# A change to a kernel

A Trainium2 kernel in raw Bass. Each change is traced through the code before it is run; then its result is given, and at the end why.

## The inputs

From the reference program:

~~~python
D_MODEL = 1024
BATCH = 1
SEQ = 512
DEPTH = 1
HEAD_DIM = 64
SB_WIDTH = D_MODEL // 2
N_HEADS_SB = SB_WIDTH // HEAD_DIM
DSA_WIDTH = D_MODEL // 2
N_HEADS_DSA = DSA_WIDTH // HEAD_DIM
KV_DIM = HEAD_DIM
IDX_HEADS = 8
IDX_DIM = 64
INDEX_TOPK_MAX = 256
BLOCK_Q = 128
REL_BUCKETS = 32
REL_MAX_DIST = 128
N_EXPERTS = 16
N_GROUPS = 4
EXPERTS_PER_GROUP = N_EXPERTS // N_GROUPS
TOP_K = 2
D_EXPERT = D_MODEL // 2
N_MOD = 6
EPS = 1e-6
IN_SIZES = [SB_WIDTH, SB_WIDTH, SB_WIDTH,
            DSA_WIDTH, KV_DIM, KV_DIM,
            IDX_HEADS * IDX_DIM, IDX_DIM, IDX_HEADS,
            D_MODEL, D_MODEL]
N_IN = int(sum(IN_SIZES))
IN_OFFSETS = [int(o) for o in np.cumsum(IN_SIZES)[:-1]]
kernel_name = "hybrid_stickbreak_dsa_grouped_moe_adaln"
_drawn_inputs = setup_inputs
def setup_inputs(seed: int = 0) -> dict:
    key = jax.random.key(seed)
    ks = jax.random.split(key, 20)
    f32 = jnp.float32
    nrm = lambda k, shape, s: jax.random.normal(k, shape, f32) * s
    return {
        "x": nrm(ks[0], (BATCH, SEQ, D_MODEL), 1.0),
        "c": nrm(ks[1], (BATCH, D_MODEL), 1.0),
        "w_ada": nrm(ks[2], (DEPTH, D_MODEL, N_MOD * D_MODEL), 0.5 * D_MODEL ** -0.5),
        "b_ada": nrm(ks[3], (DEPTH, N_MOD * D_MODEL), 0.02),
        "norm1_g": 1.0 + nrm(ks[4], (DEPTH, D_MODEL), 0.02),
        "w_in": nrm(ks[5], (DEPTH, D_MODEL, N_IN), D_MODEL ** -0.5),
        "q_norm_g": 1.0 + nrm(ks[6], (DEPTH, HEAD_DIM), 0.02),
        "k_norm_g": 1.0 + nrm(ks[7], (DEPTH, KV_DIM), 0.02),
        "rel_bias": nrm(ks[8], (REL_BUCKETS, N_HEADS_DSA), 0.5),
        "w_o_a": nrm(ks[9], (DEPTH, SB_WIDTH, D_MODEL), SB_WIDTH ** -0.5),
        "w_o_b": nrm(ks[10], (DEPTH, DSA_WIDTH, D_MODEL), DSA_WIDTH ** -0.5),
        "w_out": nrm(ks[11], (DEPTH, D_MODEL, D_MODEL), D_MODEL ** -0.5),
        "norm2_g": 1.0 + nrm(ks[12], (DEPTH, D_MODEL), 0.02),
        "router_w": nrm(ks[13], (D_MODEL, N_EXPERTS), D_MODEL ** -0.5),
        "router_b": nrm(ks[14], (N_EXPERTS,), 0.01),
        "w_gate": nrm(ks[15], (DEPTH, N_EXPERTS, D_MODEL, D_EXPERT), D_MODEL ** -0.5),
        "w_up": nrm(ks[16], (DEPTH, N_EXPERTS, D_MODEL, D_EXPERT), D_MODEL ** -0.5),
        "w_down": nrm(ks[17], (DEPTH, N_EXPERTS, D_EXPERT, D_MODEL), D_EXPERT ** -0.5),
    }
def setup_inputs(seed=0):
    import zlib
    import numpy as np
    out = dict(_drawn_inputs(seed))
    spreads = {}
    factors = {'norm1_g': 5.329,
     'q_norm_g': 8.0,
     'k_norm_g': 8.0,
     'rel_bias': 3.441,
     'norm2_g': 3.106,
     'router_b': 3.045}
    for name, (base, spread) in spreads.items():
        noise = np.random.default_rng([zlib.crc32(name.encode()), seed]).standard_normal(out[name].shape)
        drawn = base * np.exp(spread * noise) if base else spread * noise
        out[name] = __import__('jax').numpy.asarray(drawn.astype(out[name].dtype))
    for name, factor in factors.items():
        out[name] = (out[name] * factor).astype(out[name].dtype)
    return out
~~~

## The kernel

This version passes the check below. Parts that the changes do not touch are left out, as marked.

~~~python
from contextlib import ExitStack
import numpy as np
import concourse.bass as bass
from concourse import mybir
F32 = mybir.dt.float32
F32R = mybir.dt.float32r
BF16 = mybir.dt.bfloat16
I32 = mybir.dt.int32
ALU = mybir.AluOpType
ACT = mybir.ActivationFunctionType
AX = mybir.AxisListType
P = 128
D = 1024
S = 512
KD = D // P
NT = S // P
# ... lines 17 to 20 left out
N_EXP = 16
# ... lines 22 to 45 left out
EC = 6
# ... lines 47 to 56 left out
def hybrid_layer(nc, x, c, w_ada, b_ada, norm1_g, w_in, q_norm_g, k_norm_g, rel_bias, w_o_a, w_o_b,
                 w_out, norm2_g, router_w, router_b, w_gate, w_up, w_down, onehot, out):
    mod_d = nc.dram_tensor("mod_scratch", [2, 1, 2 * D], F32, kind="Internal").ap()
# ... lines 60 to 62 left out
    def at(name, shape, dt, kb):
        assert BASE + kb * 1024 + int(np.prod(shape[1:])) * (2 if dt == BF16 else 4) <= 229368
        return nc.alloc_sbuf_tensor_at(name, [P] + shape, dt, offset=BASE + int(kb * 1024))
# ... lines 66 to 72 left out
    hn = at("hn", [NT, D], F32, 128)
    xres = at("xres", [NT, D], F32, 112)
# ... lines 75 to 117 left out
    r_pr = at("r_pr", [NG, EPG], F32, 173.25)
    r_gs = at("r_gs", [NT, GROUPS], F32, 173.5)
    r_best = at("r_best", [NT, GROUPS], F32, 173.5625)
    r_tot = at("r_tot", [NT], F32, 173.625)
# ... lines 122 to 128 stand in the diff
    silu = at("silu", [F_EXP], F32, 178)
    hidT_hi = at("hidT_hi", [4, P], F32R, 180)
    hidT_lo = at("hidT_lo", [4, P], F32R, 198)
    gate2 = at("gate2", [D], F32, 174)
# ... lines 133 to 136 left out
    small = [202.0]
    def tiny(name, shape, dt=F32):
        kb = small[0]
        n = int(np.prod(shape)) * (2 if dt == BF16 else 4)
        small[0] = kb + (n + 31) // 32 * 32 / 1024
        return at(name, shape, dt, kb)
    ident = tiny("ident", [P])
    ones = tiny("ones", [P])
    slot_t = at("slot_t", [NT, N_EXP, 4], F32R, small[0])
    negones = tiny("negones", [P])
# ... lines 147 to 154 stand in the diff
    neg_gt = tiny("neg_gt", [P], BF16)
    iota = tiny("iota", [P])
    c_col = tiny("c_col", [KD])
    sc_col = tiny("sc_col", [KD])
# ... lines 159 to 165 left out
    st = tiny("st", [NT, 10])
# ... lines 167 to 173 left out
    slot_tok = tiny("slot_tok", [N_EXP], I32)
    with ExitStack() as ctx:
        psum = ctx.enter_context(nc.psum_tensor("ps", [P, 8, 512], F32))
        ps = [psum[:, i, :] for i in range(8)]
        zt = [psum[:, 0:2, :], psum[:, 2:4, :]]
        sd = psum[:, 5:7, :]
        def sem(name):
            return ctx.enter_context(nc.semaphore(name))
# ... lines 182 to 218 left out
        N_EARLY = len(chunks)
# ... lines 220 to 224 left out
        mixed, rest = chunks[:N_EARLY], ada_list
        for ch, n in zip(chunks[N_EARLY:], (0, 0, 4, 4, 3, 5, 0, 0)):
            mixed += rest[:n] + [ch]
            rest = rest[n:]
# ... lines 229 to 235 left out
        for half in range(2):
# ... lines 237 to 239 left out
        for half in range(2):
# ... lines 241 to 261 left out
        raw_in = [sem(f"raw_in{i}") for i in range(RAW + 2)]
        chunk_split = sem("chunk_split")
        hi_ready = sem("hi_ready")
        w_used = sem("w_used")
        ld_x = [sem(f"ld_x_tile{i}") for i in range(NT)]
        ld_c, ld_bg, ld_small, ld_rel = (sem(n) for n in ("ld_c", "ld_bias_gain", "ld_small", "ld_rel"))
        ld_toepA, ld_toepB, ld_x2, ld_g1, ld_r2, ld_g2 = (
            sem(n) for n in ("ld_toepA", "ld_toepB", "ld_x2", "ld_gate1", "ld_rows2", "ld_gate2"))
        ld_bada = {part: sem(f"ld_bada{part}") for part in (1, 2)}
        gate_ps, gate_sb, gate_sig = sem("gates_ps"), sem("gates_sb"), sem("gates_sig")
        st_bias, st_mod, st_out = sem("st_bias"), sem("st_mod"), sem("st_out")
        const_ready = sem("const_ready")
        pool_chain = sem("pool_chain")
        dve_chain = sem("dve_chain")
        act_chain = sem("act_chain")
        sc_ready = sem("sc_ready")
        bias_ps, bias_sb = sem("bias_ps"), sem("bias_sb")
        seg_ready = sem("seg_ready")
        evac = [sem("evac_low"), sem("evac_high")]
        early_ok, bg_ps, bg_sb = sem("early_constants"), sem("bias_gain_ps"), sem("bias_gain_sb")
        h_ss, h_sd, h_rows, xT_ps, xT_sb, hT_hi, hT_sp = (
            sem(n) for n in ("h_ss", "h_sd", "h_rows", "xT_ps", "xT_sb", "hT_hi", "hT_sp"))
        mod1_ps, mod1_sb, h_full = (sem(n) for n in ("mod1_ps", "mod1_sb", "h_full"))
        qk_var, qk_sd, qk_norm = sem("qk_var"), sem("qk_sd"), sem("qk_norm")
        z_ps, z_soft, sp_ready, s_ps, a_ready = (
            sem(n) for n in ("z_ps", "z_soft", "sp_ready", "s_ps", "a_ready"))
        oa_ps, oa_hi, oa_sp = sem("oa_ps"), sem("oa_hi"), sem("oa_sp")
        side_ps, side_sb = sem("side_ps"), sem("side_sb")
        score_ok, score_cut = sem("score_ok"), sem("score_cut")
        mask_ready = sem("mask_ready")
        l_ps, l_sb, p_exp, p_norm, pT_ps, pT_sb = (
            sem(n) for n in ("l_ps", "l_sb", "p_exp", "p_norm", "pT_ps", "pT_sb"))
        ob_ps, ob_hi, ob_sp = sem("ob_ps"), sem("ob_hi"), sem("ob_sp")
        merged_ok, m_hi, m_sp = sem("merged_ok"), sem("m_hi"), sem("m_sp")
        x1_ready, h2_ss, h2_base, h2_sd, h2_rs, h2_rows, st_rows = (
            sem(n) for n in ("x1_ready", "h2_ss", "h2_base", "h2_sd", "h2_rs", "h2_rows", "st_rows"))
# ... lines 298 to 310 stand in the diff
                ("ka", 1, True), ("ada2", 1, None), ("qi", 0, True), ("va", 1, False)]
        for half in range(2):
            SEGS += [(f"oa{half}", 0, True), (f"ob{half}", 1, True)]
        SEGS += [("wo0", 0, False), ("wo1", 1, False)]
        seg_at = {name: n for n, (name, _, _) in enumerate(SEGS)}
        def seg_done(name, m):
            return 4 * seg_at[name] + m + 1
        def half_before(name):
            half = SEGS[seg_at[name]][1]
# ... lines 320 to 351 left out
        def _(sp):
            sp.dma_start(c_col[:, :], c[0].rearrange("(k p) -> p k", p=P),
                         allow_slow_non_contiguous=True).then_inc(ld_c, 16)
            def load(n):
# ... lines 356 to 359 left out
                for a, b, src in pieces:
                    sp.dma_start(cols(raw[r], a, b, nk), src).then_inc(raw_in[r], 16)
# ... lines 362 to 372 left out
            def stage_loads(X, e, b, first_):
                z0 = 0 if first_ else 10 - 6 * b
# ... lines 375 to 413 left out
        def _(pool):
# ... lines 415 to 445 left out
            pool.dma_start(qkg[:, 0:DH], q_norm_g.partition_broadcast(P).rearrange("p a d -> p (a d)")).then_inc(ld_small, 16)
            pool.dma_start(qkg[:, DH:2 * DH], k_norm_g.partition_broadcast(P).rearrange("p a d -> p (a d)")).then_inc(ld_small, 16)
            pool.dma_start(rw[:, :, :], router_w.rearrange("(k p) e -> p k e", p=P)).then_inc(ld_small, 16)
            pool.dma_start(rb[:, :], router_b.partition_broadcast(P)).then_inc(ld_small, 16)
            pool.wait_ge(hT_sp, 4)
            for part in (1, 2):
                link(pool.memset(acc[part % 2][:, :], 0.0))
                pool.dma_start(acc[part % 2][0:1, :], b_ada[:, part * 2 * D:(part + 1) * 2 * D]).then_inc(ld_bada[part], 16)
# ... lines 454 to 459 left out
            pool.dma_start(mod_d[0], modrow[0:1, :]).then_inc(st_mod, 16)
            pool.wait_ge(evac[1], half_before("ada2") + 4)
            pool.dma_start(mod_d[1], modrow[0:1, :]).then_inc(st_mod, 16)
# ... lines 463 to 474 left out
            pool.wait_ge(st_mod, 32)
            pool.dma_start(xres[:, :, :], x[0].rearrange("(t p) d -> p t d", p=P)).then_inc(ld_x2, 16)
            pool.dma_start(gate1[:, :], mod_d[0][:, 0:D].partition_broadcast(P).rearrange("p a d -> p (a d)")).then_inc(ld_g1, 16)
            pool.wait_ge(ob_ps, 2 * NT)
# ... lines 479 to 484 stand in the diff
                pool.dma_start(ov[:, tt], xres[:, tt]).then_inc(st_x1, 16)
                pool.wait_ge(h2_rows, tt + 1)
                pool.dma_start(rows_d.rearrange("(t p) d -> p t d", p=P)[:, tt], hn[:, tt]).then_inc(st_rows, 16)
            pool.wait_ge(r_ps, NT)
            pool.dma_start(gate2[:, :], mod_d[1][:, D:2 * D].partition_broadcast(P).rearrange("p a d -> p (a d)")).then_inc(ld_g2, 16)
            pool.wait_ge(st_x1, 16 * NT)
            def scatter(X):
                pool.wait_ge(y_sb, 2 * X + 2)
                if X:
                    pool.wait_ge(scat, 16 * X)
# ... lines 495 to 506 stand in the diff
                for X in range(X0, X0 + N_EXP, 2):
                    if X > X0:
                        scatter(X - 2)
                    if X + 2 < X0 + N_EXP:
                        fetch(X + 2)
                        fetch(X + 3)
                    if X > X0:
                        scatter(X - 1)
                scatter(X0 + N_EXP - 2)
                scatter(X0 + N_EXP - 1)
# ... lines 517 to 520 left out
            with pool.If(more > 0):
                for p in range(1, PASSES):
                    expert_pass(p * N_EXP)
                pool.wait_ge(scat, 16 * PASSES * N_EXP)
            pool.wait_ge(scat, 16 * N_EXP)
        @block.tensor
        def _(pe):
# ... lines 528 to 536 left out
            def seg(name, X, between=None):
# ... lines 538 to 541 left out
                for ci, n in enumerate(raws):
# ... lines 543 to 545 left out
                    for m in range(4):
                        for k in range(4):
                            kk = 4 * ci + k
# ... lines 549 to 702 left out
            def gates_to(end):
                while n_fill[0] < min(end, 128):
                    t = n_fill[0]
                    n_fill[0] += 1
                    b, kk = t // 8, t % 8
# ... lines 708 to 748 left out
            def turn(p):
# ... lines 750 to 810 left out
            def logit_bias():
# ... lines 812 to 816 left out
            def router(tt, k0=0, k1=KD):
# ... lines 818 to 822 left out
                elif k0 == 0:
                    pe.wait_ge(x1T_act, 4)
                    pe.wait_ge(x1_ready, 5)
# ... lines 826 to 834 left out
            def out_cols(m, ci, k0, k1):
                split_ready(wo1[ci])
                for k in range(k0, k1):
                    kk = 4 * ci + k
                    last = three(bank("wo1", m)[:, :], tuple(x_[:, kk, P * m:P * m + P] for x_ in H),
                                 wpart(w_of[wo1[ci]], k, 0, 512), kk == 0, kk == KD - 1)
                if k1 == 4:
                    if ci:
                        last.then_inc(seg_ready, 1)
# ... lines 844 to 871 left out
                      stop=False, skip_group_check=True)
            for tt in range(NT):
                last = pe.matmul(pos[:, N_EXP * (tt + 1):].rearrange("p (t e) -> p t e", e=N_EXP), ones[:, :],
# ... lines 875 to 904 stand in the diff
                for k in range(4):
                    kk = 4 * (cc % 2) + k
                    m = three(ps[cc // 2][:, :], (hgT_hi[:, b, kk, :], hgT_lo[:, b, kk, :]),
# ... lines 908 to 918 stand in the diff
                        for k in range(2):
                            f = 2 * h + k
                            a = D * k + 512 * n
                            m = three(ps[5 + n][:, :], (hidT_hi[:, f, :], hidT_lo[:, f, :]),
                                      (e_hi[s_][:, a:a + 512], e_lo[s_][:, a:a + 512]), f == 0, f == 3)
                    m.then_inc(e_used, 1)
            def turn_hid(X):
                pe.wait_ge(hid_ok, X + 1)
                for f in range(4):
                    t = pe.transpose(ps[4][:, P * f:P * f + P], silu[:, P * f:P * f + P], ident[:, :])
                t.then_inc(hidT_ps, 1)
            def stage(X, e, b, first_, last_, more_=True):
# ... lines 931 to 960 stand in the diff
                    stage(X0 + q * 2, q * 2, 0, False, False)
# ... lines 962 to 974 stand in the diff
            n_chain = [0]
            def link(ins):
                n_chain[0] += 1
# ... lines 978 to 992 left out
            for tt in range(NT):
                act.wait_ge(ld_x[tt], 16)
                act.activation(junk1[tt % 2][:, :], xres[:, tt, :], ACT.Square, accum_out=st[:, tt, 0:1]).then_inc(h_ss, 1)
                act.wait_ge(h_ss, tt + 1)
                act.activation(st[:, tt, 1:2], st[:, tt, 0:1], ACT.Sqrt, bias=epsc[:, 0:1], scale=1.0 / D).then_inc(h_sd, 1)
            raws = [n for n in range(N_RAW) if n in w_of]
            todo = iter(raws)
            def x_copy(k, src):
                act.activation(xT[:, k, :], ps[src][:, :], ACT.Copy).then_inc(xT_sb, 1)
            def h_high(u):
                act.wait_ge(mod1_sb, u + 1)
                for k in PARTS[u]:
                    src = xT[:, k, :] if k else ps[0][:, :]
                    if k:
                        act.wait_ge(xT_sb, KD - 1)
                    act.activation(hfull[:, k % 4, :], src, ACT.Identity, bias=mod1[:, 0, k:k + 1],
                                   scale=mod1[:, 1, k:k + 1]).then_inc(h_full, 1)
                    act.wait_ge(h_full, k + 1)
                    act.activation(act_hi[:, k, :], hfull[:, k % 4, :], ACT.Copy).then_inc(hT_hi, 1)
# ... lines 1012 to 1025 left out
            def seg_copy(name, dst, scale=1.0):
                half = SEGS[seg_at[name]][1]
# ... lines 1028 to 1129 left out
            def exps(p):
# ... lines 1131 to 1133 left out
                for r in range(2):
                    c_ = 2 * (p % 2) + r
                    act.activation(lrow[p % 2][:, r, 0:w], lrow[p % 2][:, r, 0:w], ACT.Exp, scale=-1.0,
                                   bias=nmax[:, c_:c_ + 1],
# ... lines 1138 to 1149 left out
            def ob_high(n):
                i, g = n // 2, n % 2
                act.wait_ge(ob_ps, n + 1)
                act.activation(obT[0][:, 2 * g:2 * g + 2, P * i:P * i + P],
                               ps[6][:, 0:2 * P].rearrange("p (e s) -> p e s", e=2), ACT.Copy).then_inc(ob_hi, 1)
# ... lines 1155 to 1175 left out
            def merge_high(k):
                act.wait_ge(merged_ok, k + 1)
                act.wait_ge(gate_ps, 16)
                act.activation(act_hi[:, k, :], g_a[:, k, :], ACT.Copy).then_inc(m_hi, 1)
# ... lines 1180 to 1186 left out
            def square(half, tt):
                n = 4 * half + tt
                act.wait_ge(x1_ready, n + 1)
                if n:
                    act.wait_ge(h2_ss, n)
                act.activation(junk[:, :], xres[:, tt, 512 * half:512 * half + 512], ACT.Square,
                               accum_out=st[:, tt, 2 + half:3 + half]).then_inc(h2_ss, 1)
            def deviation(tt):
                act.wait_ge(h2_ss, NT + tt + 1)
                act.wait_ge(h2_base, 1)
                act.activation(st[:, tt, 5:6], st[:, tt, 3:4], ACT.Sqrt, bias=st[:, tt, 4:5], scale=1.0 / D
                               ).then_inc(h2_sd, 1)
            def x1_copy(half, tt):
                n = 4 * half + tt
                act.wait_ge(x1T_ps, n + 1)
                if half and tt >= 2:
# ... lines 1203 to 1211 stand in the diff
                if not isinstance(z, int) or z >= E_SPL:
                    act.wait_ge(e_used, z - E_SPL + 1)
                elif z < 3:
                    act.wait_ge(*used[N_W - 3 + z])
                else:
                    act.wait_ge(h2_rows, NT)
                    act.wait_ge(r_ps, NT)
                    act.wait_ge(st_x1, 16 * NT)
                act.activation(e_hi[s_][:, :], e_raw[r][:, :], ACT.Copy).then_inc(e_top, 1)
# ... lines 1221 to 1223 left out
            high_e(0, 0, 1)
            for tt in range(NT):
                x1_copy(0, tt)
            for tt in range(NT - 1):
# ... lines 1228 to 1256 stand in the diff
                nz, nz0 = EC * X + 4, 4 + 6 * b
                high_e(z + 3, z0 + 3, Y + 1)
                if not first_:
                    high_e(z + 4, z0 + 4, Y + 1)
                act.wait_ge(e_used, z + 2)
                if not isinstance(X, int) or X >= 1:
                    act.wait_ge(hidT_ps, X)
                act.activation(silu[:, :], ps[0][:, :], ACT.Silu).then_inc(silu_ok, 1)
# ... lines 1265 to 1290 stand in the diff
                    stage(X0 + q * 2, Y0 + q, 0, False, False)
                    stage(X0 + q * 2 + 1, Y0 + q, 1, False, False)
                stage(X0 + N_EXP - 2, Y0 + N_EXP // 2 - 1, 0, False, False)
                stage(X0 + N_EXP - 1, Y0 + N_EXP // 2 - 1, 1, False, True)
            expert_pass(0, 0)
# ... lines 1296 to 1302 left out
        def _(dve):
# ... lines 1304 to 1308 left out
            def low(n):
# ... lines 1310 to 1314 left out
                dve.tensor_tensor(lo, r, hi.bitcast(F32), ALU.subtract).then_inc(chunk_split, 1)
            def ada_step(n):
# ... lines 1317 to 1322 left out
                dve.scalar_tensor_tensor(out=a, in0=raw[raw_slot[n]][:, :], scalar=sc_col[:, k:k + 1], in1=a,
                                         op0=ALU.mult, op1=ALU.add).then_inc(chunk_split, 1)
# ... lines 1325 to 1332 left out
            for tt in range(NT):
                dve.wait_ge(h_sd, tt + 1)
                link(dve.reciprocal(st[:, tt, 1:2], st[:, tt, 1:2]))
                dve.tensor_scalar(xres[:, tt, :], xres[:, tt, :], st[:, tt, 1:2], None, ALU.mult).then_inc(h_rows, 1)
# ... lines 1337 to 1530 left out
            def gated(name):
                half, k = int(name[2]), {"a": 0, "b": 1}[name[1]]
                dve.wait_ge(gate_sig, 2 * half + k + 1)
                for m in range(4):
                    j = 4 * half + m
                    dve.wait_ge(seg_ready, seg_done(name, m))
                    t = (g_a, g_b)[k][:, j, :]
                    dve.tensor_tensor(t, bank(name, m)[:, :], t, ALU.mult).then_inc(evac[k], 1)
                    if k:
                        dve.wait_ge(evac[1], half_before(name) + m + 1)
                        dve.tensor_tensor(g_a[:, j, :], g_a[:, j, :], t, ALU.add).then_inc(merged_ok, 1)
# ... lines 1542 to 1556 left out
            def residual(half, m):
                name = f"wo{half}"
                dve.wait_ge(seg_ready, seg_done(name, m))
                t = etmp[m % 2][:, :]
                a = slice(512 * half, 512 * half + 512)
                dve.tensor_tensor(t, bank(name, m)[:, :], gate1[:, a], ALU.mult).then_inc(evac[half], 1)
                dve.wait_ge(evac[half], half_before(name) + m + 1)
                dve.tensor_tensor(xres[:, m, a], xres[:, m, a], t, ALU.add).then_inc(x1_ready, 1)
            def prepare():
                dve.wait_ge(ld_r2, 48)
                link(dve.scalar_tensor_tensor(out=amp2c[:, :], in0=sc2c[:, :], scalar=1.0, in1=g2c[:, :], op0=ALU.add,
                                              op1=ALU.mult))
# ... lines 1569 to 1576 stand in the diff
            def logit(tt):
                dve.wait_ge(r_ps, tt + 1)
                dve.wait_ge(h2_rs, tt + 1)
                src = ps[4][:, 0:N_EXP] if tt == 3 else ps[3][:, N_EXP * tt:N_EXP * tt + N_EXP]
                link(dve.scalar_tensor_tensor(out=comb[:, tt, :], in0=src, scalar=st[:, tt, 5:6], in1=lbias[:, :],
                                              op0=ALU.mult, op1=ALU.add))
                dve.tensor_reduce(nmax[:, tt:tt + 1], comb[:, tt, :], AX.X, ALU.max, negate=True).then_inc(r_lg, 1)
# ... lines 1584 to 1592 left out
            dve.tensor_scalar(st[:, :, 4:5], st[:, :, 2:3], 1.0 / D, EPS, ALU.mult, ALU.add).then_inc(h2_base, 1)
            def low_e(z, zi):
                r, s_ = zi % E_RAW, zi % E_SPL
# ... lines 1596 to 1620 stand in the diff
                mine = v.unsqueeze(3).broadcast_to([P, n, EPG, EPG])
                other = v.unsqueeze(2).broadcast_to([P, n, EPG, EPG])
                dve.tensor_tensor(r_gt[:, 0:n], other, mine, ALU.is_gt)
# ... lines 1624 to 1627 left out
                link(dve.tensor_reduce(dst, r_gt[:, 0:n], AX.X, ALU.add))
# ... lines 1629 to 1636 left out
            dve.tensor_tensor(pr, r_top[:, :, :], bestb, ALU.mult).then_inc(r_sel, 1)
# ... lines 1638 to 1643 left out
            dve.tensor_tensor(slot_t[:, :, :, 2], wts, slot_t[:, :, :, 1].bitcast(F32), ALU.subtract).then_inc(tab_ok, 1)
# ... lines 1645 to 1649 left out
            link(dve.tensor_tensor(posm[:, :, :], posm[:, :, :], counts[:, :].unsqueeze(1).broadcast_to([P, NT, N_EXP]),
                                   ALU.add))
            rank = r_gt[:, :, :, :].rearrange("p a b c -> p (a b c)")[:, 0:NT * N_EXP].rearrange("p (t e) -> p t e", t=NT)
            link(dve.tensor_tensor(rank, ps[5][:, 0:NT * N_EXP].rearrange("p (t e) -> p t e", t=NT), posm[:, :, :],
                                   ALU.subtract))
            link(dve.tensor_tensor(rank, rank, comb[:, :, :], ALU.mult))
            link(dve.tensor_tensor(posm[:, :, :], posm[:, :, :], rank, ALU.add))
# ... lines 1657 to 1675 stand in the diff
                    dve.wait_ge(scat, 16 * X)
                for n in range(2):
# ... lines 1678 to 1692 stand in the diff
                nz, nz0 = EC * X + 4, 4 + 6 * b
                if not first_ and not second_:
                    scaled(X - 2, e - 2, b)
                low_e(z + 3, z0 + 3)
                if b == 0 and more_:
                    pick(X + 2, e + 2)
                if not first_:
                    low_e(z + 4, z0 + 4)
                    low_e(z + 5, z0 + 5)
                low_e(nz, nz0)
                dve.wait_ge(silu_ok, X + 1)
                dve.wait_ge(e_used, z + 4)
# ... lines 1705 to 1752 stand in the diff
                    dve.wait_ge(hg_ps, p * (2 * N_EXP))
# ... lines 1754 to 1760 stand in the diff
def kernel(**inputs):
    import concourse.bacc as bacc
    from concourse.bass_utils import run_bass_kernel_spmd
# ... lines 1764 to 1771 left out
~~~

## The check

Each version is built for the chip and then run in the instruction-level simulator with its race detector on. The run must end, and the outputs must be finite and agree with the reference within bounds. A version can fail by a data race, a semaphore race, a deadlock, NaN or inf, wrong values, a read of memory that it has not written, or a refusal by the build. The simulator fills memory that was never written with NaN and refuses most reads of bytes that still belong to an earlier tile. The race detector takes semaphore waits and drains, with what follows from them, as order. Queue order serves between TensorE's matmuls and transposes, except in the row-tile case below; on another engine it does not order a compute instruction's write after an earlier compute instruction's read, whatever the distance. It also counts as data races, when nothing orders them, two engines on one PSUM bank and 32-partition quadrant, reads included; two matmuls from different row tiles of one tiling mode into one bank and quadrant; and two Pool instructions in which different Q7 cores both read or both write the same 16 partitions, the cores being counted from each operand's start partition. A wait on an engine's compute instruction covers its earlier compute instructions. Most reads of SBUF or PSUM bytes last written under another tensor's name are refused, padding included.

## Change 1, to the kernel above

~~~diff
--- before.py
+++ after.py
@@ -122,7 +122,9 @@
     lbias = at("lbias", [N_EXP], F32, 173.65625)
     hgT_hi = at("hgT_hi", [2, KD, P], F32R, 144)
     hgT_lo = at("hgT_lo", [2, KD, P], F32R, 152)
-    hm = at("hm", [2, KD, P], F32, 152)
+    amp2r = at("amp2r", [D], F32, 160)
+    shift2r = at("shift2r", [D], F32, 164)
+    g2r = at("g2r", [D], F32, 148)
     ys = at("ys", [D], F32, 160)
     gx = [at(f"gx{i}", [D], F32, 164 + 4 * i) for i in range(2)]
     sel = [at(f"sel{i}", [NT, P], F32R, (200, 172)[i]) for i in range(2)]
@@ -147,8 +149,8 @@
     negtri = tiny("negtri", [P])
     posm = at("posm", [NT, N_EXP], F32, small[0])
     before = tiny("before", [P])
-    sc2c, sh2c, g2c, amp2c, nsh2c = (at(n, [KD], F32, small[0] + i / 32)
-                                     for i, n in enumerate(("sc2c", "sh2c", "g2c", "amp2c", "nsh2c")))
+    sc2c, sh2c, g2c, amp2c = (at(n, [KD], F32, small[0] + i / 32)
+                                     for i, n in enumerate(("sc2c", "sh2c", "g2c", "amp2c")))
     identb = tiny("identb", [P], BF16)
     slot_w = at("slot_w", [N_EXP], F32, small[0])
     neg_ge = tiny("neg_ge", [P], BF16)
@@ -298,13 +300,16 @@
         x1T_ps, x1T_act, x1T_dve, r_ps, r_exp, r_sel, pos_ps, route_ok = (
             sem(n) for n in ("x1T_ps", "x1T_by_act", "x1T_by_dve", "router_ps", "router_exp", "route_sel", "pos_ps",
                              "route_ok"))
-        prep_ok, lb_ps, lb_ok, hg_hm = sem("router_prep"), sem("logit_bias_ps"), sem("logit_bias"), sem("hg_less_shift")
+        prep_ok, lb_ps, lb_ok = sem("router_prep"), sem("logit_bias_ps"), sem("logit_bias")
+        ld_rw2, amp_ok, rows_amp = sem("ld_rows2_wide"), sem("amp2_row"), sem("rows_by_amp")
+        hidT_h2, hidT_sp2 = sem("hidT_hi_rest"), sem("hidT_split_rest")
         r_lg = sem("router_logits")
         sel_ready, hg_ps, hg_hi, hg_sp, g_ps, u_ps, silu_ok, hid_ok, hidT_ps, hidT_h, hidT_sp = (
             sem(n) for n in ("sel_ready", "hg_ps", "hg_hi", "hg_split", "gate_ps", "up_ps", "silu_ok", "hid_ok",
                              "hidT_ps", "hidT_hi", "hidT_split"))
         st_x1, idx_ok, y_sb, scat = sem("st_x1"), sem("slot_index"), sem("y_scaled"), sem("scattered")
-        tab_ok, ws_ps, posm_ok, rows_in = sem("slot_table"), sem("slot_ps"), sem("posm_ok"), sem("rows_in")
+        tab_ok, ws_ps, posm_ok = sem("slot_table"), sem("slot_ps"), sem("posm_ok")
+        rows_in = [sem("rows_in_even"), sem("rows_in_odd")]
         e_in = [sem(f"expert_in{i}") for i in range(E_RAW)]
         e_top, e_split, e_used = sem("expert_hi"), sem("expert_split"), sem("expert_used")
         SEGS = [("misc", 1, None), ("qb", 0, False), ("qa", 1, True), ("ada1", 0, None),
@@ -479,6 +484,10 @@
             for dst, src in ((sc2c, mod_d[1][0, 0:D]), (sh2c, mod_d[0][0, D:2 * D]), (g2c, norm2_g[0])):
                 pool.dma_start(dst[:, :], src.rearrange("(k p) -> p k", p=P), allow_slow_non_contiguous=True
                                ).then_inc(ld_r2, 16)
+            for dst, src in ((amp2r, mod_d[1][:, 0:D]), (shift2r, mod_d[0][:, D:2 * D])):
+                pool.dma_start(dst[:, :], src.partition_broadcast(P).rearrange("p a d -> p (a d)")).then_inc(ld_rw2, 16)
+            pool.wait_ge(seg_ready, seg_done("ob1", 3))
+            pool.dma_start(g2r[:, :], norm2_g.partition_broadcast(P).rearrange("p a d -> p (a d)")).then_inc(ld_rw2, 16)
             ov = out[0].rearrange("(t p) d -> p t d", p=P)
             for tt in range(NT):
                 pool.wait_ge(x1_ready, NT + tt + 1)
@@ -495,12 +504,12 @@
                 pool.indirect_dma_start(out[0], bass.IndirectOffsetOnAxis(slot_tok[:, X % N_EXP:X % N_EXP + 1], 0),
                                         ys[:, :], None, compute_op=ALU.add).then_inc(scat, 16)
             def fetch(X):
-                pool.wait_ge(idx_ok, X - X % 2 + 2)
+                pool.wait_ge(idx_ok, X + 1)
                 if X >= 2:
-                    pool.wait_ge(hg_ps, 2 * (X - X % 2))
+                    pool.wait_ge(hg_ps, 2 * X - 2)
                 pool.indirect_dma_start(gx[X % 2][:, :], None, rows_d,
                                         bass.IndirectOffsetOnAxis(slot_tok[:, X % N_EXP:X % N_EXP + 1], 0)
-                                        ).then_inc(rows_in, 16)
+                                        ).then_inc(rows_in[X % 2], 16)
             def expert_pass(X0):
                 fetch(X0)
                 fetch(X0 + 1)
@@ -875,30 +884,33 @@
                                  comb[:, tt:tt + 1, :].broadcast_to([P, NT - tt, N_EXP]), start=False,
                                  stop=(tt == NT - 1), skip_group_check=True)
             last.then_inc(pos_ps, 1)
-            def turn_rows(X, units):
-                for u in units:
-                    if u == 0:
-                        pe.wait_ge(rows_in, 16 * X + 32)
-                    if not isinstance(X, int) or X > 0 or u >= 2:
-                        pe.wait_ge(hg_sp, 2 * X + u - 1)
-                    for j in range(2):
-                        kk = 2 * u + j
-                        for b in range(2):
-                            last = pe.transpose(ps[2 + u % 2][:, P * (2 * j + b):P * (2 * j + b) + P],
-                                                gx[b][:, P * kk:P * kk + P], ident[:, :])
+            def turn_rows(X, b):
+                pe.wait_ge(rows_in[b], 8 * X + 16 - 8 * b)
+                if not isinstance(X, int) or X > 0:
+                    pe.wait_ge(hg_sp, 2 * X)
+                for u in range(2):
+                    for j in range(4):
+                        kk = 4 * u + j
+                        last = pe.transpose(ps[2 + u][:, P * j:P * j + P], gx[b][:, P * kk:P * kk + P], ident[:, :])
                     last.then_inc(hg_ps, 1)
-            def slot_table(X, e):
-                pe.wait_ge(sel_ready, X + 2)
+            def slot_table(X, e, singly=False):
+                pe.wait_ge(sel_ready, X + (1 if singly else 2))
                 if not isinstance(X, int) or X > 0:
                     pe.wait_ge(idx_ok, X)
                 else:
                     pe.wait_ge(tab_ok, 1)
                 for b in range(2):
+                    if singly and b:
+                        pe.wait_ge(sel_ready, X + 2)
+                        pe.wait_ge(idx_ok, X + 1)
                     for tt in range(NT):
                         last = pe.matmul(ps[7][:, 4 * b:4 * b + 4], sel[b][:, tt, :],
                                          slot_t[:, tt, bass.ds(e + b, 1), :].rearrange("p a n -> p (a n)"),
                                          start=(tt == 0), stop=(tt == NT - 1))
-                last.then_inc(ws_ps, 2)
+                    if singly:
+                        last.then_inc(ws_ps, 1)
+                if not singly:
+                    last.then_inc(ws_ps, 2)
             def up_chunk(X, cc, b, z0, z):
                 pe.wait_ge(e_split, z + 1)
                 s_ = (z0 + cc) % E_SPL
@@ -908,11 +920,14 @@
                               (e_hi[s_][:, 512 * k:512 * k + 512], e_lo[s_][:, 512 * k:512 * k + 512]),
                               kk == 0, kk == KD - 1)
                 m.then_inc(e_used, 1)
-            def down(X, z0, z):
-                pe.wait_ge(hidT_sp, X + 1)
-                if not isinstance(X, int) or X > 0:
-                    pe.wait_ge(y_sb, 2 * X)
-                for h in range(2):
+            def down(X, z0, z, halves=(0, 1), rest=None):
+                if 0 in halves:
+                    pe.wait_ge(hidT_sp, X + 1)
+                    if not isinstance(X, int) or X > 0:
+                        pe.wait_ge(y_sb, 2 * X)
+                for h in halves:
+                    if h and rest is not None:
+                        pe.wait_ge(hidT_sp2, rest)
                     pe.wait_ge(e_split, z + h + 1)
                     s_ = (z0 + h) % E_SPL
                     for n in range(2):
@@ -931,30 +946,30 @@
                 z0 = 0 if first_ else 10 - 6 * b
                 z = EC * X - (0 if first_ else 2)
                 fresh = isinstance(X, int) and X == 0
-                if b == 0:
-                    pe.wait_ge(hg_sp, 2 * X + 2)
+                pe.wait_ge(hg_sp, 2 * X + 1)
                 if not fresh:
                     pe.wait_ge(silu_ok, X)
                 up_chunk(X, 0, b, z0, z)
-                if b == 0:
-                    pe.wait_ge(hg_sp, 2 * X + 4)
+                pe.wait_ge(hg_sp, 2 * X + 2)
                 up_chunk(X, 1, b, z0, z + 1)
                 if not fresh:
                     pe.wait_ge(hid_ok, X)
                 up_chunk(X, 2, b, z0, z + 2)
                 up_chunk(X, 3, b, z0, z + 3)
-                if b == 1 and not last_:
-                    turn_rows(X + 1, (0, 1))
+                if last_:
+                    down(X - 1, z0 + 4, z + 4, (0,))
+                    turn_hid(X)
+                    down(X - 1, z0 + 4, z + 4, (1,))
+                    return
+                turn_rows(X + 1, 1 - b)
                 if not first_:
                     down(X - 1, z0 + 4, z + 4)
-                if b == 1 and not last_:
-                    turn_rows(X + 1, (2, 3))
                 turn_hid(X)
                 if b == 0 and more_:
                     slot_table(X + 2, e + 2)
-            def expert_pass(X0):
-                slot_table(X0, 0)
-                turn_rows(X0, range(4))
+            def expert_pass(X0, turn):
+                slot_table(X0, 0, True)
+                turn_rows(X0, 0)
                 stage(X0, 0, 0, True, False)
                 stage(X0 + 1, 1, 1, False, False)
                 with pe.Fori(1, N_EXP // 2 - 1) as q:
@@ -962,13 +977,13 @@
                     stage(X0 + q * 2 + 1, q * 2 + 1, 1, False, False)
                 stage(X0 + N_EXP - 2, N_EXP - 2, 0, False, False, False)
                 stage(X0 + N_EXP - 1, N_EXP - 1, 1, False, True)
-                down(X0 + N_EXP - 1, 10, EC * (X0 + N_EXP) - 2)
-            expert_pass(0)
+                down(X0 + N_EXP - 1, 10, EC * (X0 + N_EXP) - 2, (0, 1), turn)
+            expert_pass(0, 1)
             pe.wait_ge(route_ok, 1)
             more = pe.value_load(over[0:1, 0:1], min_val=0, max_val=1)
             with pe.If(more > 0):
                 with pe.Fori(1, PASSES) as p:
-                    expert_pass(p * N_EXP)
+                    expert_pass(p * N_EXP, p + 1)
                 pe.nop()
         @block.scalar
         def _(act):
@@ -1203,9 +1218,6 @@
                     act.wait_ge(r_ps, tt - 1)
                 dst = x1T_b[tt % 2][:, :, :] if half else x1T_a[:, tt, :, :]
                 act.activation(dst, ps[n % 3][:, :].rearrange("p (k s) -> p k s", k=4), ACT.Copy).then_inc(x1T_act, 1)
-            def rows_scaled(tt):
-                act.wait_ge(h2_rs, tt + 1)
-                act.activation(hn[:, tt, :], xres[:, tt, :], ACT.Copy, scale=st[:, tt, 5:6]).then_inc(h2_rows, 1)
             def high_e(z, zi, turn):
                 r, s_ = zi % E_RAW, zi % E_SPL
                 act.wait_ge(e_in[r], 16 * turn)
@@ -1228,29 +1240,19 @@
                 square(1, tt)
                 deviation(tt)
                 x1_copy(1, tt)
-                rows_scaled(tt)
             square(1, NT - 1)
             deviation(NT - 1)
             act.preload_act_table_set("natural_log_exp_and_others")
             for tt in range(NT):
                 act.wait_ge(r_lg, tt + 1)
                 act.activation(comb[:, tt, :], comb[:, tt, :], ACT.Exp, bias=nmax[:, tt:tt + 1]).then_inc(r_exp, 1)
-            rows_scaled(NT - 1)
             high_e(1, 1, 1)
             high_e(2, 2, 1)
-            def hg_high(X, u):
-                act.wait_ge(hg_ps, 2 * X + u + 1)
-                for j in range(2):
-                    kk = 2 * u + j
-                    last = act.activation(hgT_hi[:, :, kk, :], ps[2 + u % 2][:, 2 * P * j:2 * P * j + 2 * P].rearrange(
-                        "p (b s) -> p b s", b=2), ACT.Identity, bias=sh2c[:, kk:kk + 1], scale=amp2c[:, kk:kk + 1])
-                last.then_inc(hg_hi, 1)
-                act.wait_ge(hg_hi, 2 * X + u + 1)
-                for j in range(2):
-                    kk = 2 * u + j
-                    last = act.activation(hm[:, :, kk, :], hgT_hi[:, :, kk, :].bitcast(F32), ACT.Identity,
-                                          bias=nsh2c[:, kk:kk + 1])
-                last.then_inc(hg_hm, 1)
+            def hg_high(X, b):
+                for u in range(2):
+                    act.wait_ge(hg_ps, 2 * X + u + 1)
+                    act.activation(hgT_hi[:, b, 4 * u:4 * u + 4, :], ps[2 + u][:, :].rearrange("p (k s) -> p k s", k=4),
+                                   ACT.Copy).then_inc(hg_hi, 1)
             def stage(X, Y, b, first_, last_):
                 z = EC * X - (0 if first_ else 2)
                 z0 = 0 if first_ else 10 - 6 * b
@@ -1265,26 +1267,26 @@
                 if not first_:
                     high_e(z + 5, z0 + 5, Y + 1)
                 high_e(nz, nz0, Y + 1)
-                turn = b == 1 and not last_
-                if turn:
-                    hg_high(X + 1, 0)
-                    hg_high(X + 1, 1)
+                if not last_:
+                    hg_high(X + 1, 1 - b)
                 high_e(nz + 1, nz0 + 1, Y + 1)
-                if turn:
-                    high_e(nz + 2, nz0 + 2, Y + 2)
-                    hg_high(X + 1, 2)
-                    hg_high(X + 1, 3)
                 act.wait_ge(hidT_ps, X + 1)
+                if last_:
+                    act.activation(hidT_hi[:, 0:2, :], ps[4][:, 0:2 * P].rearrange("p (k s) -> p k s", k=2), ACT.Copy
+                                   ).then_inc(hidT_h, 1)
+                    act.wait_ge(e_used, nz)
+                    act.wait_ge(hidT_sp, X + 1)
+                    act.activation(hidT_hi[:, 2:4, :], ps[4][:, 2 * P:4 * P].rearrange("p (k s) -> p k s", k=2), ACT.Copy
+                                   ).then_inc(hidT_h2, 1)
+                    return
                 act.activation(hidT_hi[:, :, :], ps[4][:, :].rearrange("p (k s) -> p k s", k=4), ACT.Copy
                                ).then_inc(hidT_h, 1)
-                if not last_ and not turn:
-                    high_e(nz + 2, nz0 + 2, Y + 1)
+                high_e(nz + 2, nz0 + 2, Y + 1 + b)
             def expert_pass(X0, Y0):
                 if not isinstance(X0, int):
                     for cc in range(3):
                         high_e(EC * X0 + cc, cc, Y0 + 1)
-                for u in range(4):
-                    hg_high(X0, u)
+                hg_high(X0, 0)
                 stage(X0, Y0, 0, True, False)
                 stage(X0 + 1, Y0, 1, False, False)
                 with act.Fori(1, N_EXP // 2 - 1) as q:
@@ -1569,8 +1571,22 @@
                 dve.tensor_tensor(rwm[:, :, :], rw[:, :, :], amp2c[:, :].unsqueeze(2).broadcast_to([P, KD, N_EXP]), ALU.mult)
                 link(dve.memset(slot_t[:, :, :, :].bitcast(F32), 0.0))
                 dve.tensor_copy(slot_t[:, :, :, 0], tid[:, :].unsqueeze(2).broadcast_to([P, NT, N_EXP]))
-                dve.tensor_scalar(nsh2c[:, :], sh2c[:, :], -1.0, None, ALU.mult)
                 dve.tensor_copy(shb[:, :, :], sh2c[:, :].unsqueeze(2).broadcast_to([P, KD, P])).then_inc(prep_ok, 1)
+            def amp_row():
+                dve.wait_ge(ld_rw2, 48)
+                dve.scalar_tensor_tensor(out=amp2r[:, :], in0=amp2r[:, :], scalar=1.0, in1=g2r[:, :], op0=ALU.add,
+                                         op1=ALU.mult).then_inc(amp_ok, 1)
+                dve.wait_ge(amp_ok, 1)
+            def by_amp(half, t0, t1):
+                a = slice(512 * half, 512 * half + 512)
+                dve.wait_ge(x1_ready, 4 * half + t1)
+                dve.tensor_tensor(hn[:, t0:t1, a], xres[:, t0:t1, a],
+                                  amp2r[:, a].unsqueeze(1).broadcast_to([P, t1 - t0, 512]), ALU.mult).then_inc(rows_amp, 1)
+            def modulated(tt):
+                dve.wait_ge(rows_amp, 2 + tt)
+                dve.wait_ge(h2_rs, tt + 1)
+                dve.scalar_tensor_tensor(out=hn[:, tt, :], in0=hn[:, tt, :], scalar=st[:, tt, 5:6], in1=shift2r[:, :],
+                                         op0=ALU.mult, op1=ALU.add).then_inc(h2_rows, 1)
             def rstd(tt):
                 dve.wait_ge(h2_sd, tt + 1)
                 dve.reciprocal(st[:, tt, 5:6], st[:, tt, 5:6]).then_inc(h2_rs, 1)
@@ -1596,25 +1612,35 @@
                 dve.wait_ge(e_top, z + 1)
                 dve.tensor_tensor(e_lo[s_][:, :], e_raw[r][:, :], e_hi[s_][:, :].bitcast(F32), ALU.subtract
                                   ).then_inc(e_split, 1)
+            amp_row()
+            by_amp(0, 0, NT)
             dve.wait_ge(lb_ps, 1)
             dve.tensor_tensor(lbias[:, :], ps[3][:, 64:64 + N_EXP], rb[:, :], ALU.add).then_inc(lb_ok, 1)
             dve.wait_ge(lb_ok, 1)
             low_e(0, 0)
             residual(1, 0)
+            by_amp(1, 0, 1)
             rstd(0)
             residual(1, 1)
+            by_amp(1, 1, 2)
+            modulated(0)
             logit(0)
             rstd(1)
             residual(1, 2)
+            by_amp(1, 2, 3)
+            modulated(1)
             logit(1)
             rstd(2)
             residual(1, 3)
+            by_amp(1, 3, 4)
             logit(2)
             dve.wait_ge(x1T_ps, 2 * NT)
             dve.wait_ge(r_ps, 2)
             dve.tensor_copy(x1T_b[1][:, :, :], ps[1][:, :].rearrange("p (k s) -> p k s", k=4)).then_inc(x1T_dve, 1)
             rstd(3)
+            modulated(2)
             logit(3)
+            modulated(3)
             dve.wait_ge(r_exp, NT)
             pr = comb[:, :, :].rearrange("p t (g e) -> p (t g) e", g=GROUPS)
             def ranks(dst, v, n):
@@ -1657,19 +1683,17 @@
             dve.tensor_scalar(over[:, :], over_f[:, :], P + 0.5, None, ALU.is_gt).then_inc(route_ok, 1)
             def pick(X, e):
                 if not isinstance(X, int) or X >= 2:
-                    dve.wait_ge(hg_ps, 2 * X)
                     dve.wait_ge(ws_ps, X)
                 for b in range(2):
                     dve.tensor_tensor(sel[b][:, :, :], iota[:, :].unsqueeze(1).broadcast_to([P, NT, P]),
                                       posm[:, :, bass.ds(e + b, 1)].broadcast_to([P, NT, P]), ALU.is_equal
                                       ).then_inc(sel_ready, 1)
-            def slot_index(X, e, again):
-                dve.wait_ge(ws_ps, X + 2)
+            def slot_index(X, e, again, b):
+                dve.wait_ge(ws_ps, X + b + 1)
                 if again:
-                    dve.wait_ge(scat, 16 * (X - N_EXP + 2))
-                found = ps[7][:, 0:8].rearrange("p (b n) -> p b n", n=4)
-                dve.tensor_copy(slot_tok[:, bass.ds(e, 2)].unsqueeze(2), found[:, :, 0:1])
-                dve.tensor_reduce(slot_w[:, bass.ds(e, 2)], found[:, :, 1:3], AX.X, ALU.add).then_inc(idx_ok, 2)
+                    dve.wait_ge(scat, 16 * (X - N_EXP + 1 + b))
+                dve.tensor_copy(slot_tok[:, bass.ds(e + b, 1)], ps[7][:, 4 * b:4 * b + 1])
+                dve.tensor_reduce(slot_w[:, bass.ds(e + b, 1)], ps[7][:, 4 * b + 1:4 * b + 3], AX.X, ALU.add).then_inc(idx_ok, 1)
             def scaled(X, e, b, last_=False):
                 dve.wait_ge(e_used, EC * X + (6 if last_ else 10))
                 if not isinstance(X, int) or X >= 1:
@@ -1678,15 +1702,11 @@
                     dve.scalar_tensor_tensor(out=ys[:, 512 * n:512 * n + 512], in0=ps[5 + n][:, :],
                                              scalar=slot_w[:, bass.ds(e, 1)], in1=gate2[:, 512 * n:512 * n + 512],
                                              op0=ALU.mult, op1=ALU.mult).then_inc(y_sb, 1)
-            def hg_low(X, u):
-                dve.wait_ge(hg_hm, 2 * X + u + 1)
-                for j in range(2):
-                    kk = 2 * u + j
-                    last = dve.scalar_tensor_tensor(
-                        out=hgT_lo[:, :, kk, :], in0=ps[2 + u % 2][:, 2 * P * j:2 * P * j + 2 * P].rearrange(
-                            "p (b s) -> p b s", b=2), scalar=amp2c[:, kk:kk + 1], in1=hm[:, :, kk, :], op0=ALU.mult,
-                        op1=ALU.subtract)
-                last.then_inc(hg_sp, 1)
+            def hg_low(X, b):
+                for u in range(2):
+                    dve.wait_ge(hg_hi, 2 * X + u + 1)
+                    dve.tensor_tensor(hgT_lo[:, b, 4 * u:4 * u + 4, :], ps[2 + u][:, :].rearrange("p (k s) -> p k s", k=4),
+                                      hgT_hi[:, b, 4 * u:4 * u + 4, :].bitcast(F32), ALU.subtract).then_inc(hg_sp, 1)
             def stage(X, e, b, first_, second_, last_, again, more_=True):
                 z = EC * X - (0 if first_ else 2)
                 z0 = 0 if first_ else 10 - 6 * b
@@ -1705,48 +1725,50 @@
                 if not isinstance(X, int) or X >= 1:
                     dve.wait_ge(hidT_ps, X)
                 dve.tensor_tensor(silu[:, :], ps[1][:, :], silu[:, :], ALU.mult).then_inc(hid_ok, 1)
-                turn = b == 1 and not last_
-                if turn:
-                    hg_low(X + 1, 0)
-                    hg_low(X + 1, 1)
+                if last_ is None:
+                    hg_low(X + 1, 1 - b)
                 low_e(nz + 1, nz0 + 1)
-                if turn:
-                    low_e(nz + 2, nz0 + 2)
-                    hg_low(X + 1, 2)
-                    hg_low(X + 1, 3)
+                if last_ is not None:
+                    dve.wait_ge(hidT_h, X + 1)
+                    dve.tensor_tensor(hidT_lo[:, 0:2, :], ps[4][:, 0:2 * P].rearrange("p (k s) -> p k s", k=2),
+                                      hidT_hi[:, 0:2, :].bitcast(F32), ALU.subtract).then_inc(hidT_sp, 1)
+                    dve.wait_ge(hidT_h2, last_)
+                    dve.tensor_tensor(hidT_lo[:, 2:4, :], ps[4][:, 2 * P:4 * P].rearrange("p (k s) -> p k s", k=2),
+                                      hidT_hi[:, 2:4, :].bitcast(F32), ALU.subtract).then_inc(hidT_sp2, 1)
+                    return
                 dve.wait_ge(hidT_h, X + 1)
                 dve.tensor_tensor(hidT_lo[:, :, :], ps[4][:, :].rearrange("p (k s) -> p k s", k=4),
                                   hidT_hi[:, :, :].bitcast(F32), ALU.subtract).then_inc(hidT_sp, 1)
                 if b == 0 and more_:
-                    slot_index(X + 2, e + 2, again)
-                if not last_ and not turn:
-                    low_e(nz + 2, nz0 + 2)
-            def expert_pass(X0):
+                    for j in range(2):
+                        slot_index(X + 2, e + 2, again, j)
+                low_e(nz + 2, nz0 + 2)
+            def expert_pass(X0, turn):
                 again = not isinstance(X0, int)
                 pick(X0, 0)
-                slot_index(X0, 0, again)
+                for j in range(2):
+                    slot_index(X0, 0, again, j)
                 if again:
                     for cc in range(3):
                         low_e(EC * X0 + cc, cc)
                 else:
                     low_e(1, 1)
-                for u in range(4):
-                    hg_low(X0, u)
+                hg_low(X0, 0)
                 if not again:
                     low_e(2, 2)
                     dve.wait_ge(ld_g2, 16)
-                stage(X0, 0, 0, True, False, False, again)
-                stage(X0 + 1, 1, 1, False, True, False, again)
-                stage(X0 + 2, 2, 0, False, False, False, again)
-                stage(X0 + 3, 3, 1, False, False, False, again)
+                stage(X0, 0, 0, True, False, None, again)
+                stage(X0 + 1, 1, 1, False, True, None, again)
+                stage(X0 + 2, 2, 0, False, False, None, again)
+                stage(X0 + 3, 3, 1, False, False, None, again)
                 with dve.Fori(2, N_EXP // 2 - 1) as q:
-                    stage(X0 + q * 2, q * 2, 0, False, False, False, again)
-                    stage(X0 + q * 2 + 1, q * 2 + 1, 1, False, False, False, again)
-                stage(X0 + N_EXP - 2, N_EXP - 2, 0, False, False, False, again, False)
-                stage(X0 + N_EXP - 1, N_EXP - 1, 1, False, False, True, again)
+                    stage(X0 + q * 2, q * 2, 0, False, False, None, again)
+                    stage(X0 + q * 2 + 1, q * 2 + 1, 1, False, False, None, again)
+                stage(X0 + N_EXP - 2, N_EXP - 2, 0, False, False, None, again, False)
+                stage(X0 + N_EXP - 1, N_EXP - 1, 1, False, False, turn, again)
                 scaled(X0 + N_EXP - 2, N_EXP - 2, 0)
                 scaled(X0 + N_EXP - 1, N_EXP - 1, 1, True)
-            expert_pass(0)
+            expert_pass(0, 1)
             more = dve.value_load(over[0:1, 0:1], min_val=0, max_val=1)
             with dve.If(more > 0):
                 with dve.Fori(1, PASSES) as p:
@@ -1754,7 +1776,7 @@
                     dve.wait_ge(ws_ps, p * N_EXP)
                     dve.tensor_scalar(posm[:, :, :], posm[:, :, :], float(-P), None, ALU.add).then_inc(posm_ok, 1)
                     dve.wait_ge(posm_ok, p)
-                    expert_pass(p * N_EXP)
+                    expert_pass(p * N_EXP, p + 1)
                 dve.nop()
 _INS = ["x", "c", "w_ada", "b_ada", "norm1_g", "w_in", "q_norm_g", "k_norm_g", "rel_bias", "w_o_a", "w_o_b", "w_out",
         "norm2_g", "router_w", "router_b", "w_gate", "w_up", "w_down"]
~~~

### Trace

1. Hunks in order.
 - Allocation: `hm` goes; `amp2r` 160–164, `shift2r` 164–168, `g2r` 148–152 KiB arrive. `nsh2c` goes.
 - Semaphores: `ld_rw2`, `amp_ok`, `rows_amp`, `hidT_h2`, `hidT_sp2` arrive, `hg_hm` goes, `rows_in` becomes two.
 - Pool: three broadcast loads; `fetch` waits `idx_ok` X+1 and `hg_ps` 2X-2.
 - PE: `turn_rows(X, b)` per expert into banks 2 and 3, `slot_table` singly, `down` by halves, a new last stage.
 - ACT: `rows_scaled` goes, `hg_high` becomes a plain copy, `hidT_hi` is split in the last stage.
 - DVE: `amp_row`, `by_amp`, `modulated`; `pick` loses its `hg_ps` wait; `slot_index` per slot; `hg_low` per half; split `hidT_lo`.

2. New rows, first bytes. `amp2r` and `shift2r` are loaded after `st_mod` 32, from the slices `sc2c` and `sh2c` use. Is `amp_row` early? It waits `ld_rw2` 48, which is three DMAs of 16. `amp_ok` 1 orders the in-place result before `by_amp`. The broadcast forms match those of `gate1` and `qkg`. Former owners of 148–168 and of `hn` lie in left-out lines; the printed waits are `ob_ps` 2*NT, `seg_done("ob1", 3)` and `x1_ready` 4.

3. `by_amp`/`modulated` counts. `by_amp(0,0,4)` waits `x1_ready` 4 and gives `rows_amp` 1. `by_amp(1,0,1)` waits 5 and gives 2; the last waits 8 and gives 5. `modulated(0)` wants 2, `modulated(2)` wants 4 (issued after the fourth `by_amp`), `modulated(3)` wants 5. Each waits `h2_rs` tt+1 after its `rstd`, so the scalar read is held by a semaphore, one of the cures that the Trainium skill's VectorE page names for a same-engine read after write. The value is x1·(1+scale)·g·rstd + shift, the quantity the old transposed affine gave. The router still uses `rwm` and raw x1.

4. `h2_rows` changes from ACT to DVE. Does `high_e` at z ≥ 3 lose cover of ACT's own reads of `xres`? `deviation(3)` waits `h2_ss` 8, `rstd(3)` waits `h2_sd` 4, and `modulated(3)` waits `h2_rs` 4. `h2_rows` 4 therefore still covers every square, and the new DVE reads of `xres` as well. Pool stores `hn[:, tt]` after `h2_rows` tt+1.

5. Overlays. `gx[0]` (164–168) lies on `shift2r`: `fetch(0)` waits `idx_ok` 1, after `modulated(3)` on DVE. `ys` (160–164) lies on `amp2r`: `scaled(0)` waits `e_used` 10, which follows from fetched rows. `g2r` lies on `hgT_hi[:, 1]`, written for X=1 well after `amp_ok`. Every reader uses the name that wrote the bytes.

6. `rows_in` values: `turn_rows(0,0)` waits 16 on the even one, X=1 waits 8+16-8=16 on the odd one, X=2 waits 32, X=15 waits 128, X=16 waits 144. Can two fetches share one semaphore in flight? `fetch(X)` waits `hg_ps` 2X-2, the end of `turn_rows(X-2)`, which itself waited for its predecessor. The same wait protects `gx[X%2]`. One gather is in flight per semaphore, so a partial count from a later DMA cannot satisfy the earlier wait, the hazard the DMA page describes.

7. Slot tables. First pass: PE b=0 waits `sel_ready` 1 and `tab_ok`, gives `ws_ps` 1; DVE `slot_index` j=0 reads bank 7 and gives `idx_ok` 1; PE b=1 waits `sel_ready` 2 and `idx_ok` 1. Bank 7 is never shared and there is no cycle. Later `slot_table(2)` waits `sel_ready` 4 and `idx_ok` 2, giving `ws_ps` 4. `pick(2)` waits `ws_ps` 2, the last read of both `sel` buffers; the removed `hg_ps` wait protected nothing else, since `sel` (200–202, 172–174) misses `gx` and PE's `ws_ps` ends its reads. In later passes slot X=16 waits `scat` 16, so the scatter that used column 0 has finished.

8. Turning. PE writes banks 2 and 3 after `hg_sp` 2X, which is all of the previous expert's DVE reads. ACT reads bank 2 at `hg_ps` 2X+1, DVE at `hg_hi` 2X+1, while ACT may be in bank 3: separate banks. Is `hgT_hi[:, 1-b]` still being multiplied? Its last readers are stage X-1's matmuls, before the transposes on the same PE queue; the TensorE page gives matmuls completion in program order, so `hg_ps` covers them. `up_chunk` 0 uses kk 0–3 after `hg_sp` 2X+1, chunk 1 uses kk 4–7 after 2X+2.

9. Deadlock, X=1 to 5. Stage 1 turns 2, needing `fetch(2)`: `idx_ok` 3 comes from stage 0's end, `hg_ps` 2 is met. `fetch(3)` needs `hg_ps` 4, given in stage 0. Stage 3 turns 4: pool passes `scatter(0)` on `y_sb` 2 from DVE stage 2, then `idx_ok` 5 from that stage's end and `hg_ps` 6 from stage 1. `fetch(5)` needs `hg_ps` 8 from stage 2, ahead of `scatter(1)`. Stage 5 repeats it. At the end `fetch(15)` needs `hg_ps` 28, from stage 12, before stage 14 turns 15.

10. Chunk order on ACT and DVE: stage 0 handles 3,4,5,6; stage 1 handles 7 to 12. The moved `high_e(nz + 2, ..., Y + 1 + b)` keeps the old turns, Y+1 for b=0 and Y+2 for b=1. PE first needs nz+2 in the next stage, so placing it after the `hidT` copy closes no cycle.

11. Last stage, X=15, z=88, nz=94. PE does `down(14)` half 0 (f 0,1), then `turn_hid`, then half 1 (f 2,3). ACT overwrites `hidT_hi` 0:2 at `hidT_ps` 16, after half 0. Could 2:4 be overwritten during half 1? ACT waits `e_used` 94: 88 plus four up and two down chunks is 94, exactly half 1's end. It also waits `hidT_sp` 16, so DVE is out of bank 4. DVE takes 2:4 after `hidT_h2` 1, and `down(15)` half 1 waits `hidT_sp2` 1. `down(15)` half 0 waits `y_sb` 30 from `scaled(14)`, which waits `e_used` 94; no cycle. Pass p uses p+1 for both new semaphores.

12. Forecast. No fault follows from the printed lines. The riskiest new access is ACT's write of `hidT_hi[:, 2:4]` against `down(14)`, closed by `act.wait_ge(e_used, nz)`. The remaining doubt is the hidden owners of `hn`, 148–152 and 160–168 KiB, since `by_amp(0, 0, NT)` now writes all four tiles of `hn` sooner. A pass is expected.

Verdict before the run: it passes the check (chance of passing: 80 in 100).

### Result

The version passed the check. It also gave the right result on a Trainium2 chip.

## Why change 1 passed

A near version failed with a data race:

~~~text
PsumBankConflict: PSUM bank conflict (core 0): Activation READ(ps) and the earlier DVE READ(ps) both use PSUM bank 4, partitions 0-31, and nothing orders them: the earlier instruction is DVE instruction #741 and engine Activation is only synchronized with DVE instructions through #739.
Prior Instruction I-7822 : DVE TensorTensor wait:S[hidT_hi]>=16 out=[dt.float32r@hidT_lo_144_set:[[512, 128], [1, 256]]] in=[dt.float32@ps_set+2048:[[4096, 128], [1, 256]], dt.float32@hidT_hi_143_set:[[512, 128], [1, 256]]] op=AluOpType.subtract  update:S[hidT_split]++1
[cut]
~~~

From that version to this one:

~~~diff
--- before.py
+++ after.py
@@ -1275,5 +1275,6 @@
                     act.activation(hidT_hi[:, 0:2, :], ps[4][:, 0:2 * P].rearrange("p (k s) -> p k s", k=2), ACT.Copy
                                    ).then_inc(hidT_h, 1)
-                    act.wait_ge(e_used, nz + 0)
+                    act.wait_ge(e_used, nz)
+                    act.wait_ge(hidT_sp, X + 1)
                     act.activation(hidT_hi[:, 2:4, :], ps[4][:, 2 * P:4 * P].rearrange("p (k s) -> p k s", k=2), ACT.Copy
                                    ).then_inc(hidT_h2, 1)
~~~

The change splits the last stage's `hidT` work in two. DVE reads bank 4 columns 0:2*P to form `hidT_lo[:, 0:2, :]`. ACT then reads columns 2*P:4*P of the same bank to fill `hidT_hi[:, 2:4, :]`. The columns are disjoint, but the bank and the quadrants are the same. The rule is in the Trainium skill's PSUM page (two engines on one bank and quadrant collide, reads included), and the message applies it.

`act.wait_ge(hidT_sp, X + 1)` keeps it right. With X = 15 it waits for 16, which is the increment on DVE's first subtraction. In the other direction, DVE's second read waits `hidT_h2`, and its first waits `hidT_h`, so the two engines alternate.

The near version lacked only that line. It kept `e_used` at `nz + 0`, the same value 94. That wait counts PE's chunks, and PE's half 1 of `down(X - 1, ...)` does not depend on DVE's first subtraction of this stage. The message fits: the earlier instruction is a DVE subtract waiting `hidT_hi` >= 16 and updating `hidT_split`, and Activation was synchronized with DVE only through #739, short of #741. `e_used` still has its own task, keeping `hidT_hi[:, 2:4, :]` until PE has read it.

The trace in hindsight. Step 11 decided it: it recounts `e_used` as 88 plus four plus two, 94, and names `hidT_sp` 16 as what gets "DVE ... out of bank 4".

Step 7's "`ws_ps` 2, the last read of both `sel` buffers" is true at `pick(2)`; in general `pick(X)` waits `ws_ps` X, which covers the reads for X-2 and X-1. 

Step 12 ranked the `e_used` line as the closing one; the run shows the neighbouring `hidT_sp` wait is equally needed. Steps 2 and 12 left open the hidden owners of `hn`, 148–152 and 160–168 KiB; the pass settles that the checker finds no fault there, and the chip result was right.

To carry over. When one PSUM bank's evacuation is split between ACT and DVE by columns, check that each engine's next read of that bank waits on the other engine's last read, since a wait on PE's progress orders the other engine only as far as PE has itself waited for it.
